# A change to a kernel

A Trainium2 kernel in raw Bass. Each change is traced through the code before it is run; then its result is given, and at the end why.

## The inputs

From the reference program:

~~~python
D_MODEL = 1024
BATCH = 1
SEQ = 512
DEPTH = 2
N_EVEN = (DEPTH + 1) // 2
N_ODD = DEPTH // 2
LRU_WIDTH = D_MODEL // 2
LRU_HEADS = 8
LRU_HEAD_DIM = LRU_WIDTH // LRU_HEADS
LRU_CONV = 4
LRU_C = 8.0
LRU_MIN_RAD = 0.9
LRU_MAX_RAD = 0.999
SC_WIDTH = D_MODEL // 2
SC_CONV = 3
EVEN_IN = 2 * LRU_WIDTH + 3 * SC_WIDTH
SGU_WIDTH = D_MODEL // 2
SGU_HEADS = 8
SGU_HEAD_DIM = SGU_WIDTH // SGU_HEADS
CHUNK = 128
FOX_HEADS = 8
FOX_HEAD_DIM = 64
FOX_WIDTH = FOX_HEADS * FOX_HEAD_DIM
Q_BLOCK = 128
ODD_IN = 2 * SGU_WIDTH + 3 * FOX_WIDTH + FOX_HEADS
D_FF = 2816
FFN_CONV = 3
EPS = 1e-6
DEPTH_2 = 1
GRID_W = 64
CTX_LEN = 256
N_MOD = 6
GDN_HEADS = 8
GDN_DK = 128
GDN_DV = 128
GDN_CONV = 5
GDN_CHUNK = 64
DT_MIN = 0.001
DT_MAX = 0.1
GDN_QKV_W = GDN_HEADS * (2 * GDN_DK + GDN_DV)
MLA_HEADS = 8
MLA_Q_LORA = 384
MLA_KV_LORA = 256
MLA_NOPE = 128
MLA_ROPE = 64
MLA_V = 128
MLA_QK = MLA_NOPE + MLA_ROPE
ROPE_THETA = 10000.0
ROPE_AXIS = MLA_ROPE // 2
ROPE_FREQS = ROPE_AXIS // 2
def setup_inputs(seed=0):
    out = dict(first_inputs(seed))
    for name, value in second_inputs(seed + 1).items():
        if name != "x":
            out[name + "_2"] = value
    return out
def setup_inputs(seed=0):
    import zlib
    import numpy as np
    out = dict(_drawn_inputs(seed))
    spreads = {}
    factors = {'lru_ba': 7.205,
     'lru_bx': 4.539,
     'sgu_norm': 5.094,
     'fox_bf': 4.632,
     'ctx_2': 3.003,
     'b_mod_2': 4.4,
     'norm_attn_2': 8.0,
     'norm_mlp_2': 27.013,
     'gdn_out_norm_2': 21.507,
     'mla_q_a_norm_2': 22.512,
     'mla_kv_a_norm_2': 28.595,
     'q_norm_2': 8.0,
     'k_norm_2': 21.948}
    for name, (base, spread) in spreads.items():
        noise = np.random.default_rng([zlib.crc32(name.encode()), seed]).standard_normal(out[name].shape)
        drawn = base * np.exp(spread * noise) if base else spread * noise
        out[name] = jnp.asarray(drawn.astype(out[name].dtype))
    for name, factor in factors.items():
        out[name] = (out[name] * factor).astype(out[name].dtype)
    return out
~~~

## The kernel

This version passes the check below. Parts that the changes do not touch are left out, as marked.

~~~python
from contextlib import ExitStack
import numpy as np
import concourse.bass as bass
from concourse import mybir
F32, F32R, BF16, U32 = mybir.dt.float32, mybir.dt.float32r, mybir.dt.bfloat16, mybir.dt.uint32
ACT = mybir.ActivationFunctionType
ALU = mybir.AluOpType
AX = mybir.AxisListType
P = 128
T = 512
TC = 256
D = 1024
KD = D // P
EPS = 1e-6
NT = T // P
# ... lines 16 to 24 left out
        self.sem = sem
        self.base = base
        self.total = 0
    def up(self, amount=1):
        self.total += amount
        return self.sem
    def count(self, n):
        return n + self.base
class Chain:
    def __init__(self, nc, ctx, name):
        self.sem = ctx.enter_context(nc.semaphore(name))
# ... lines 36 to 42 left out
    def up(self):
        if self.loop:
            self.j += 1
        else:
            self.n += 1
        return self.sem
    def now(self):
        return self.n if not self.loop else self.loop[0] * self.loop[1] + (self.n + self.j)
class Segment:
    def __init__(self, src, n, k, tiles, cols=None):
        self.src, self.n, self.k, self.tiles = src, n, k, tiles
# ... lines 54 to 62 left out
        self.parity, self.turn = parity, i
class Machine:
    def __init__(self, nc, ctx):
        self.nc, self.ctx = nc, ctx
        self.signals, self.idle, self.made = {}, [], 0
# ... lines 68 to 83 left out
        self.ident = sb("ident", [P, P])
        self.ones = sb("ones", [P, 1])
        self.cum = sb("cum", [P, 2, P])
        self.bar = sb("bar", [P, 2, P])
# ... lines 88 to 92 left out
        self.psum = ctx.enter_context(nc.psum_tensor("psum", [P, 8, 512], F32))
        self.raw_full = [ctx.enter_context(nc.semaphore(f"raw_full{s}")) for s in range(2)]
        self.hi_done = ctx.enter_context(nc.semaphore("hi_done"))
        self.lo_done = ctx.enter_context(nc.semaphore("lo_done"))
# ... lines 97 to 100 left out
    def sig(self, name):
        if name not in self.signals:
            if not self.idle:
                self.idle.append((self.ctx.enter_context(self.nc.semaphore(f"signal{self.made}")), 0))
                self.made += 1
            self.signals[name] = Signal(*self.idle.pop(0))
        return self.signals[name]
    def sem(self, name):
        return self.sig(name).sem
    def count(self, name, n):
        return self.sig(name).count(n)
    def up(self, name, amount=1):
        return self.sig(name).up(amount)
# ... lines 114 to 116 left out
    def at(self, offset, *shape):
        n = int(np.prod(shape))
        v = self.arena[:, offset:offset + n] if offset < ARENA else self.tail[:, offset - ARENA:offset - ARENA + n]
        if len(shape) == 2:
            v = v.rearrange("p (a b) -> p a b", b=shape[1])
        if len(shape) == 3:
            v = v.rearrange("p (a b c) -> p a b c", b=shape[1], c=shape[2])
        return v
    def rounded(self, view):
        rounded = self.rounded_names[view.tensor.name]
        ap = [[rounded.shape[1], P]] + [list(x) for x in view.ap][1:]
        return bass.AP(tensor=rounded, offset=view.offset, ap=ap)
# ... lines 129 to 134 left out
        self.ends = {seg.g0 + seg.n - 1 for seg in segments}
    def walk(self, eng, seg, body, chain=None, per_turn=0, head=2):
        pairs = max(0, (seg.n - 2 - head) // 2)
        if pairs < 2:
            pairs = 0
# ... lines 140 to 177 left out
    def dve_unit(self, dve, unit):
        if isinstance(unit.u, int) and unit.g in self.ends:
            self.kept_hi = unit
            return
        nxt = self.ahead(unit)
        if nxt:
            self.split_hi(dve, nxt[0], unit.slot, unit.use + 1)
# ... lines 185 to 220 left out
        self.made = made
# ... lines 222 to 242 left out
def split_in_place(m, dve, hi, lo, ready, times=1):
    dve.tensor_copy(m.rounded(hi), lo).then_inc(m.vchain.up(), 1)
    dve.wait_ge(m.vchain.sem, m.vchain.now())
    dve.tensor_tensor(m.rounded(lo), lo, m.rounded(hi).bitcast(F32), ALU.subtract).then_inc(ready.up(times), 1)
def rstd_pe_sums(m, pe, acc, cols, bank, sig="ssq"):
    for i in range(cols):
        last = pe.matmul(m.psum[:, bank, i:i + 1], acc[:, i * P:(i + 1) * P], m.ones[:, 0:1],
                         start=True, stop=True)
    last.then_inc(m.up(sig), 1)
def rstd_dve_mean(m, dve, psum, mean, scale, eps=EPS):
    dve.tensor_scalar(mean, psum, scale, eps, ALU.mult, ALU.add).then_inc(m.up("mean"), 1)
def rstd_pool(m, pool, mean, half, out, count, quiet=True):
# ... lines 255 to 269 left out
        last = pe.matmul(out(i), root[:, i:i + 1].broadcast_to([P, P]), m.ident[:, :],
                         start=True, stop=True)
    last.then_inc(m.up("spread"), 1)
S_MEAN, S_ROOT, S_TMP, S_HALF = 0, 6, 12, 18
def norm_stage_parts(m, acc, gain, xh, xl, shift=None, known=None, kept=True):
# ... lines 275 to 307 left out
    def act_part(act):
        for k in range(KD):
            act.wait_ge(m.sem("xnormed"), m.count("xnormed", k + 1))
            act.activation(m.rounded(xh[:, k, :]), xl[:, k, :], ACT.Identity,
                           bias=0.0 if shift is None else shift[:, k:k + 1]).then_inc(m.up("xhigh"), 1)
# ... lines 313 to 323 left out
def col(view, i):
    return view[:, i:i + 1] if isinstance(i, int) else view[:, bass.ds(i, 1)]
class Residual:
# ... lines 327 to 338 left out
        m, last = self.m, unit.u == self.seg.n - 1
# ... lines 340 to 349 left out
            dve.wait_ge(m.sem("done"), m.count("done", self.done0 + tile + 1))
# ... lines 351 to 362 left out
            act.wait_ge(m.sem("freed"), m.count("freed", self.freed0 + tile + 1))
# ... lines 364 to 375 left out
        dve.wait_ge(m.sem("done"), m.count("done", self.done0 + (tile + 1)))
# ... lines 377 to 384 left out
        act.wait_ge(m.sem("freed"), m.count("freed", self.freed0 + tile + 1))
# ... lines 386 to 390 left out
    def dve_unit(self, dve, unit):
        if self.norm and self.seg.tiles == 1:
            self.dve_single_unit(dve, unit)
            return
        if self.norm:
            self.dve_normed_unit(dve, unit)
            return
        m, tiles = self.m, self.seg.tiles
        dve.wait_ge(m.sem("done"), m.count("done", self.done0 + (unit.u + 1) * tiles))
        m.dve_unit(dve, unit)
        for t in range(tiles):
            tile = self.tile(unit, t)
            h = pick(m.h, tile)
            bank = m.psum[:, 2 * unit.slot + t, :]
            if self.scale is None:
                ins = dve.tensor_tensor(h, bank, h, ALU.add)
            else:
                ins = dve.scalar_tensor_tensor(h, bank, col(self.scale, tile), h, ALU.mult, ALU.add)
            ins.then_inc(m.up("freed", unit.turns), 1)
            if self.squares and not (isinstance(tile, int) and tile < 2):
                self.add_square(dve, tile - 1, unit, t)
# ... lines 412 to 439 left out
            act.wait_ge(m.sem("freed"), m.count("freed", self.freed0 + tile + 1))
# ... lines 441 to 468 left out
class RawNorm:
# ... lines 470 to 475 left out
    def act_high(self, act, k, turns=1):
        act.activation(self.m.rounded(pick(self.xh, k)), pick(self.m.h, k), ACT.Identity,
                       bias=0.0, scale=col(self.gain, k)).then_inc(self.m.up(self.high, turns), 1)
# ... lines 479 to 505 left out
class Modulation:
# ... lines 507 to 530 left out
    def dve_unit(self, dve, unit, half, up):
        self.dve_first(dve, unit, half, up)
        self.dve_second(dve, unit, half, up)
    def dve_first(self, dve, unit, half, up):
# ... lines 535 to 540 left out
        dve.scalar_tensor_tensor(tmp, buffer, 1.0, self.cond[:, 0, :], ALU.mult, ALU.mult,
                                 accum_out=col(self.sums, tile * 2)).then_inc(m.vchain.up(), 1)
    def dve_second(self, dve, unit, half, up):
# ... lines 544 to 547 left out
        dve.scalar_tensor_tensor(tmp, buffer, 1.0, self.cond[:, 1, :], ALU.mult, ALU.mult,
                                 accum_out=col(self.sums, tile * 2 + 1)).then_inc(m.up(used, unit.turns), 1)
        dve.wait_ge(m.sem(used), m.count(used, unit.u + 1))
ROW_AT, HELD = ARENA + T, 6
def ffn_stage(m, segs, gain, taps, mod, gained=None, then=None):
# ... lines 553 to 558 left out
    up = [Dense(m, s, lambda k: (xh[:, k, :], xl[:, k, :])) for s in (segs[0], segs[2])]
# ... lines 560 to 609 left out
                    pe.wait_ge(m.sem("freed"), m.count("freed", f0 + (unit.u - 1) * 2))
                else:
                    pe.wait_ge(m.sem("freed"), m.count("freed", f0 - 1 + unit.u))
# ... lines 613 to 615 left out
                    pe.wait_ge(m.sem("freed"), m.count("freed", f0 + 2 * U + unit.u - 1))
                else:
                    pe.wait_ge(m.sem("freed"), m.count("freed", f0 + 2 * U - 2 + 2 * unit.u))
# ... lines 619 to 622 left out
    def act(act):
# ... lines 624 to 629 left out
        for half in range(2):
            f0 = half * per_half
            def up_unit(unit):
                before = half * U + unit.u
                for t in range(2):
# ... lines 635 to 638 left out
                    act.activation(
                        tmp[:, unit.slot, t, :], m.psum[:, 2 * unit.slot + t, :], ACT.Identity,
                        bias=col(taps, c + 3), scale=col(taps, c + 2)).then_inc(m.up("tapped", unit.turns), 1)
                    if t == 0:
                        act.wait_ge(m.sem("done"), m.count("done", f0 + unit.u * 2 + 2))
                        act.wait_ge(m.hi_done, unit.g + 2)
                        m.act_unit(act, unit)
                act.wait_ge(m.sem("freed"), m.count("freed", f0 + unit.u * 2 + 1))
                gate = tmp[:, unit.slot, 0, :]
                act.activation(gate, gate, ACT.Silu).then_inc(m.up("silu", unit.turns), 1)
                act.wait_ge(m.sem("gated"), m.count("gated", before + 1))
# ... lines 650 to 672 left out
                    dve.wait_ge(m.sem("done"), m.count("done", f0 + unit.u * 2 + (t + 1)))
# ... lines 674 to 695 left out
                dve.wait_ge(m.sem("freed"), m.count("freed", f0 + unit.u * 2 + 2))
# ... lines 697 to 729 left out
def softplus_exp(m, act, mag, y, count=1):
    act.wait_ge(m.sem("magnitude"), m.count("magnitude", count))
    act.activation(y, mag, ACT.Exp, scale=-1.0).then_inc(m.up("decayed"), 1)
def softplus_sum(m, dve, x, y, z, acc, out, count=1, between=None):
# ... lines 734 to 757 left out
def lru_stage(m, seg_in, seg_out, v, gates_w, x, vectors, first, then):
# ... lines 759 to 761 left out
    yh, yl = m.at(16384, KD, T), m.at(20480, KD, T)
# ... lines 763 to 787 left out
    def pool(pool):
        pool.wait_ge(m.lo_done, 1)
# ... lines 790 to 796 left out
        freed = m.sig("freed")
# ... lines 798 to 821 left out
    def act(act):
# ... lines 823 to 834 left out
        us = units(seg_in)
        def tap(unit):
            for t in range(2):
                j = 2 * unit.u + t
                act.wait_ge(m.sem("freed"), m.count("freed", j + 1))
                act.activation(xc[:, j, :], xs[:, t, :], ACT.Identity,
                                                   bias=col(v["lru_conv_b"], j), scale=col(v["lru_conv_w"], 12 + j)).then_inc(m.up("tapped"), 1)
        def gelu(unit):
            for t in range(2):
                act.wait_ge(m.sem("freed"), m.count("freed", 2 * unit.u + t + 1))
                g = ga[:, 2 * (unit.u - 2) + t, :]
                act.activation(g, g, ACT.Gelu_apprx_tanh).then_inc(m.up("gelu"), 1)
        def gates(j):
            for g, b in enumerate(("lru_ba", "lru_bx")):
                act.wait_ge(m.sem("gates"), m.count("gates", 2 * j + g + 1))
                act.activation(lru[j % 2][g], m.psum[:, 4 + 2 * (j % 2) + g, :],
                                                    ACT.Sigmoid, bias=col(v[b], j)).then_inc(m.up("sigmoid"), 1)
        def decays(j):
            act.wait_ge(m.sem("sp8"), m.count("sp8", 1))
            act.wait_ge(m.sem("sigmoid"), m.count("sigmoid", 2 * j + 2))
            for g, f in ((2, ACT.Exp), (3, ACT.Tanh)):
# ... lines 856 to 860 left out
        def tap_b(j):
            act.wait_ge(m.sem("freed"), m.count("freed", 10 + 2 * j))
            act.activation(bv[:, j, :], cv[:, j, :], ACT.Identity,
                                                bias=col(v["sconv_b"], j), scale=col(v["sconv_w"], 8 + j)).then_inc(m.up("btapped"), 1)
# ... lines 865 to 875 left out
    def dve(dve):
# ... lines 877 to 881 left out
        dve.tensor_tensor(m.rounded(low), raw, m.rounded(high).bitcast(F32), ALU.subtract).then_inc(m.lo_done, 1)
# ... lines 883 to 893 left out
        us = units(seg_in)
        def begin(unit):
            dve.wait_ge(m.sem("done"), m.count("done", 2 * unit.u + 2))
            m.dve_unit(dve, unit)
        def scaled(unit, t, out):
            dve.tensor_tensor(out, bank(unit, t), rb, ALU.mult).then_inc(m.up("freed"), 1)
# ... lines 900 to 929 left out
        def recur(j):
# ... lines 931 to 934 left out
            dve.tensor_tensor_scan(yl[:, j, :], b[2], b[5], 0.0, ALU.mult, ALU.add).then_inc(m.up("hidden"), 1)
            dve.wait_ge(m.sem("hidden"), m.count("hidden", j + 1))
            dve.wait_ge(m.sem("gelu"), m.count("gelu", j + 1))
            dve.tensor_tensor(yl[:, j, :], yl[:, j, :], ga[:, j, :], ALU.mult).then_inc(c.up(), 1)
            dve.wait_ge(c.sem, c.now())
            split_in_place(m, dve, yh[:, j, :], yl[:, j, :], m.sig("yready"))
# ... lines 941 to 943 left out
            dve.tensor_tensor(ct[:, j % 2, :], bank(unit, 0), rb2, ALU.mult).then_inc(m.up("freed"), 1)
            dve.wait_ge(m.sem("freed"), m.count("freed", 2 * unit.u + 1))
            dve.tensor_tensor(cv[:, j, :], bank(unit, 1), ct[:, j % 2, :], ALU.mult).then_inc(m.up("freed"), 1)
# ... lines 947 to 970 left out
        for unit in us[8:]:
            begin(unit)
            for t in range(2):
                j = 2 * (unit.u - 8) + t
                dve.tensor_tensor(yl[:, 4 + j, :], bank(unit, t), bv[:, j, :], ALU.mult).then_inc(m.up("freed"), 1)
                dve.wait_ge(m.sem("freed"), m.count("freed", 16 + j + 1))
                split_in_place(m, dve, yh[:, 4 + j, :], yl[:, 4 + j, :], m.sig("yready"))
        for unit in units(seg_out):
            res.dve_unit(dve, unit)
        res.dve_end(dve)
    run_stage(m, dict(sp=sp, pe=pe, act=act, dve=dve, pool=pool))
Q_AT, K_AT, V_AT, U_AT, G_AT, F_AT = 8192, 10240, 12288, 14336, 24576, 26624
Y_AT = 16384
SGU_W_AT, SGU_B_AT, SGU_N_AT = 27136, 28160, 28672
SGU_END = 29184
HEADS, HD = 8, 64
def unrolled(seg):
    return [Unit(seg, u, u % 2, u // 2, 1) for u in range(seg.n)]
def pe_token_unit(m, pe, unit, halves, tiles=NT, between=None):
    pe.wait_ge(m.lo_done, unit.g + 1)
    w = unit.seg.cols
    for i in range(tiles):
        out = m.psum[:, 2 * unit.slot + i // 2, (i % 2) * w:(i % 2 + 1) * w]
        for k in range(unit.seg.k):
            wh, wl = [m.rounded(m.ring[:, part, unit.slot, k * w:(k + 1) * w]) for part in (1, 2)]
# ... lines 996 to 1003 left out
def odd_in_stage(m, seg_f, seg_in, v, loads):
    xh, xl = m.at(0, KD, T), m.at(4096, KD, T)
    q, k_, vt, u_, g_ = [m.at(a, 4, T) for a in (Q_AT, K_AT, V_AT, U_AT, G_AT)]
    fs = [m.at(SGU_END + T * i, T) for i in range(5)]
    gsq = m.at(SGU_END + 5 * T, 2, T)
    cums = m.at(F_AT, T)
# ... lines 1010 to 1016 left out
    us = unrolled(seg_f) + unrolled(seg_in)
    ends = lambda n: 1 + 2 * n
# ... lines 1019 to 1023 left out
    def pe(pe):
        def forget_unit(unit):
            pe.wait_ge(m.lo_done, unit.g + 1)
# ... lines 1027 to 1033 left out
        for n, unit in enumerate(us):
            if n == 2:
                pe.wait_ge(m.sem("freed"), m.count("freed", 1))
            elif n in (3, 4):
                pe.wait_ge(m.sem("gfreed"), m.count("gfreed", 2 * (n - 2)))
            elif n >= 5:
                pe.wait_ge(m.sem("freed"), m.count("freed", ends(n - 4)))
# ... lines 1041 to 1046 left out
    def act(act):
        act.activation(gsq[:, 0, :], m.h[:, KD - 1, :], ACT.Square).then_inc(m.up("normsquare"), 1)
        norm.act_high(act, KD - 1)
        def weights(n):
            act.wait_ge(m.sem("done"), m.count("done", ends(n)))
# ... lines 1052 to 1056 left out
        for n in (1, 2):
            weights(n)
            for t in range(2):
                act.wait_ge(m.sem("done"), m.count("done", ends(n - 1) + t + 1))
# ... lines 1061 to 1063 left out
                                         ACT.Gelu_apprx_tanh, scale=col(norm.root, 2 * t + i))
                ins.then_inc(m.up("gfreed"), 1)
        act.wait_ge(m.sem("gfreed"), m.count("gfreed", 4))
        for i in range(NT):
            if i >= 2:
                act.wait_ge(m.sem("gsummed"), m.count("gsummed", i - 1))
# ... lines 1070 to 1075 stand in the diff
            for t in range(2):
                j = 2 * (n - 9) + t
                act.wait_ge(m.sem("freed"), m.count("freed", ends(n - 3) + t + 1))
                act.activation(u_[:, j, :], u_[:, j, :], ACT.Gelu_apprx_tanh).then_inc(m.up("ugelu"), 1)
    def dve(dve):
# ... lines 1081 to 1088 stand in the diff
            dve.tensor_scalar(fs[0], fs[0], v["fox_bf"], -1.0, ALU.add, ALU.mult).then_inc(c.up(), 1)
            dve.wait_ge(c.sem, c.now())
            softplus_abs(m, dve, fs[0], fs[1])
        def decays():
            softplus_sum(m, dve, fs[0], fs[2], fs[3], fs[4], fs[1], between=lambda: begin(1))
            dve.memset(fs[4], 1.0).then_inc(c.up(), 1)
            dve.wait_ge(c.sem, c.now())
            dve.tensor_tensor_scan(cums, fs[4], fs[1], 0.0, ALU.mult, ALU.subtract).then_inc(c.up(), 1)
            dve.wait_ge(c.sem, c.now())
        def squares():
            for i in range(NT):
                dve.wait_ge(m.sem("gsquare"), m.count("gsquare", i + 1))
                dve.tensor_reduce(sums[:, 8 * i:8 * i + 8], gsq[:, i % 2, :].rearrange(
                    "p (a b) -> p a b", b=HD), AX.X, ALU.add).then_inc(m.up("gsummed"), 1)
            dve.wait_ge(m.sem("gsummed"), m.count("gsummed", NT))
            dve.tensor_scalar(mean, sums, 1.0 / HD, EPS, ALU.mult, ALU.add).then_inc(m.up("mean"), 1)
        def roots():
            dve.wait_ge(m.sem("root"), m.count("root", 2))
            rstd_newton(m, dve, mean, root, tmp, m.sig("rstd"))
            dve.wait_ge(m.sem("rstd"), m.count("rstd", 2))
        def normed(tiles):
            for i in tiles:
# ... lines 1111 to 1118 stand in the diff
                        m.up("freed"), 1)
                elif n in (5, 6):
                    dve.tensor_tensor(k_[:, 2 * (n - 5) + t, :], b, rb, ALU.mult).then_inc(m.up("freed"), 1)
                elif n in (7, 8):
                    o = (n - 7) * 256
                    for i in range(2):
                        ins = dve.tensor_scalar(vt[:, 2 * t + i, o:o + 256], b[:, 256 * i:256 * i + 256],
                                                col(norm.root, 2 * t + i), None, ALU.mult)
                    ins.then_inc(m.up("freed"), 1)
                else:
                    dve.tensor_tensor(u_[:, 2 * (n - 9) + t, :], b, rb, ALU.mult).then_inc(m.up("freed"), 1)
# ... lines 1130 to 1138 left out
        begin(0)
        forget_gates()
        decays()
        begin(2)
        squares()
# ... lines 1144 to 1154 stand in the diff
        for n, unit in enumerate(us):
            m.pool_unit(pool, unit)
            if n == 5:
                w = m.at(SGU_W_AT, 8, P)
                pool.wait_ge(m.sem("loaded"), m.count("loaded", 16 * len(loads)))
                for h in range(0, 8, 2):
                    pool.tensor_tensor(w[:, h:h + 2, :], w[:, h:h + 2, :], m.cum[:, 0:1, :].broadcast_to([P, 2, P]),
                                       ALU.mult).then_inc(m.up("masked"), 1)
# ... lines 1163 to 1310 stand in the diff
    b = v["b_mod"][:, tiles].rearrange("p (a b) -> p a b", b=1).broadcast_to([P, tiles.stop - tiles.start, 2])
    dve.tensor_tensor(m.mods[:, tiles, :], m.mods[:, tiles, :], b, ALU.add).then_inc(m.vchain.up(), 1)
    dve.wait_ge(m.vchain.sem, m.vchain.now())
def odd_out_stage(m, seg, v, ctx):
    yh, yl = m.at(Y_AT, KD, T), m.at(Y_AT + 4096, KD, T)
    dense = Dense(m, seg, lambda k: (yh[:, k, :], yl[:, k, :]))
    res = Residual(m, seg, 0, 0, 0, True, sq_at=8192,
                   norm=RawNorm(m, m.at(ACC_AT, T), v["ffn_norm1"], m.at(0, KD, T), m.at(4096, KD, T), tag="next"))
    us = unrolled(seg)
# ... lines 1320 to 1330 left out
                pe.wait_ge(m.sem("freed"), m.count("freed", 2 * (unit.u - 1)))
# ... lines 1332 to 1339 left out
    def act(act):
# ... lines 1341 to 1347 left out
        for k in range(KD):
            act.wait_ge(m.sem("cnormed"), m.count("cnormed", k + 1))
            act.activation(xc[:, k, :], xc[:, k, :], ACT.Identity, bias=m.mods[:, k, 1:2]).then_inc(m.up("cshifted"), 1)
        for unit in us[2:]:
            res.act_unit(act, unit)
    def dve(dve):
        m.dve_kept(dve)
        add_bias(m, dve, v, slice(0, MODS_READY))
# ... lines 1356 to 1360 left out
        res.dve_unit(dve, us[0])
# ... lines 1362 to 1364 left out
        rstd_newton(m, dve, mean, root, tmp, m.sig("rstd"))
        res.dve_unit(dve, us[1])
# ... lines 1367 to 1370 left out
        for unit in us[2:]:
            res.dve_unit(dve, unit)
# ... lines 1373 to 1379 left out
TA = T + TC
NA = TA // P
XN_AT = 18432
O_AT = 24576
CTX = slice(T, TA)
# ... lines 1385 to 1396 left out
SCAN_TILES = [[4, 5, 0, 1, 2, 3], [5, 4, 3, 2, 1, 0]]
# ... lines 1398 to 1419 left out
class FirstStep:
# ... lines 1421 to 1424 left out
    def pe_gram(self, pe, d):
        n = SCAN_TILES[d][0]
        k = slice(n * P, (n + 1) * P)
# ... lines 1428 to 1431 left out
    def act_decay(self, act, d):
        m = self.m
        act.wait_ge(m.sem("barred"), m.count("barred", d + 1))
        for h in range(GH):
            e = self.e[d][:, h, :]
            last = act.activation(e, e, ACT.Exp, bias=scan_gcol(m, self.group, NEG_GC, SCAN_TILES[d][0], d, h))
        last.then_inc(m.up("firstexp"), 1)
def round_xn(m, act, xh):
    xn = m.at(XN_AT, KD, TA)
    for k in range(KD):
        act.activation(m.rounded(xh[:, k, :]), xn[:, k, :], ACT.Copy).then_inc(m.up("xhigh"), 1)
def split_xn(m, dve, xh, xl):
    xn = m.at(XN_AT, KD, TA)
    for k in range(KD):
        hi, lo = m.rounded(xh[:, k, :]), m.rounded(xl[:, k, :])
        dve.wait_ge(m.sem("xhigh"), m.count("xhigh", k + 1))
        dve.tensor_tensor(lo, xn[:, k, :], hi.bitcast(F32), ALU.subtract).then_inc(m.up("xready"), 1)
def pe_wide_unit(m, pe, unit, halves, wide, ready=False):
    pe.wait_ge(m.lo_done, unit.g + 1)
    if ready:
        for k in range(unit.seg.k):
            pe.wait_ge(m.sem("xready"), m.count("xready", k + 1))
            for t in range(unit.seg.tiles):
                o = k * unit.seg.cols + t * P
                w = [m.ring[:, part, unit.slot, o:o + P] for part in (1, 2)]
# ... lines 1457 to 1461 left out
    for t in range(unit.seg.tiles):
        for cols, out in ((slice(0, T), m.psum[:, 2 * unit.slot + t, :]),
# ... lines 1464 to 1466 left out
            for k in range(unit.seg.k):
                o = k * unit.seg.cols + t * P
                w = [m.ring[:, part, unit.slot, o:o + P] for part in (1, 2)]
                last = m.product(pe, out, w, [x[:, cols] for x in halves(k)], k == 0, k == unit.seg.k - 1)
        last.then_inc(m.up("done"), 1)
ROOT2 = slice(272, 276)
ACC2_AT, SQ2_AT, R1_AT = 31744, 0, 24576
class SecondNorm:
# ... lines 1475 to 1483 left out
    def pe_sums(self, pe):
        m = self.m
        for j, acc in enumerate((m.at(ACC_AT, T), m.at(ACC2_AT, T))):
# ... lines 1487 to 1501 left out
    def act_context(self, act):
        m = self.m
        for k in range(KD):
            act.activation(m.rounded(self.xh[:, k, CTX]), self.xc[:, k, :], ACT.Copy).then_inc(m.up("chigh"), 1)
    def act(self, act):
        m = self.m
        for k in range(KD):
            x = self.xn[:, k, 0:T]
            act.wait_ge(m.sem("xnormed"), m.count("xnormed", k + 1))
            act.activation(x, x, ACT.Identity, bias=m.mods[:, k, 0:1]).then_inc(m.up("xshifted"), 1)
            act.wait_ge(m.sem("xshifted"), m.count("xshifted", k + 1))
            act.activation(m.rounded(self.xh[:, k, 0:T]), x, ACT.Copy).then_inc(m.up("xhigh"), 1)
            if k == 1:
                act.wait_ge(m.sem("spread"), m.count("spread", 2))
                act.activation(self.r1row, m.psum[:, self.b1, :], ACT.Copy).then_inc(m.up("r1row"), 1)
    def dve(self, dve):
        m, c = self.m, self.m.vchain
        hi = lambda k, cols: m.rounded(self.xh[:, k, cols]).bitcast(F32)
        def context(k):
            dve.wait_ge(m.sem("chigh"), m.count("chigh", k + 1))
            dve.tensor_tensor(m.rounded(self.xl[:, k, CTX]), self.xc[:, k, :], hi(k, CTX), ALU.subtract).then_inc(
                m.up("cready"), 1)
        def low(k):
            dve.wait_ge(m.sem("xhigh"), m.count("xhigh", k + 1))
            dve.tensor_tensor(m.rounded(self.xl[:, k, 0:T]), self.xn[:, k, 0:T], hi(k, slice(0, T)),
                              ALU.subtract).then_inc(m.up("xready"), 1)
# ... lines 1528 to 1536 left out
        rstd_newton(m, dve, self.mean, self.r1, self.tmp, m.sig("rstd"))
# ... lines 1538 to 1565 left out
def gdn_in_stage(m, seg, seg_bd, v, group, gc_rows):
# ... lines 1567 to 1569 left out
    us = unrolled(seg)
# ... lines 1571 to 1591 left out
    def pe(pe):
# ... lines 1593 to 1597 left out
        def rows(k, i):
            out = m.psum[0:32, 6, :] if i == 0 else m.psum[0:32, 7, TC:2 * TC]
            return one(bd, out, k, spans(1)[i], k * 32, 32)
        def turn(src, n, bank):
            for h in range(GH):
                last = pe.transpose(m.psum[:, bank, h * P:(h + 1) * P], src[:, h, nt(n)], m.ident[:, :])
            last.then_inc(m.up("turned"), 1)
# ... lines 1605 to 1626 left out
                pe.wait_ge(m.sem("freed"), m.count("freed", 9))
# ... lines 1628 to 1672 left out
                pe.wait_ge(m.sem("freed"), m.count("freed", 2 * (unit.u - 1)))
# ... lines 1674 to 1701 left out
    def act(act):
# ... lines 1703 to 1711 left out
        def tap(unit, t):
            part = parts[unit.u]
            h = 2 * (unit.u % 2) + t
            w = part * 8 + GH * group + h
            act.wait_ge(m.sem("done"), m.count("done", 2 * unit.u + (2 if part else t + 1)))
# ... lines 1717 to 1720 left out
            act.wait_ge(m.sem("freed"), m.count("freed", 2 * unit.u + t + 1))
# ... lines 1722 to 1725 left out
            act.wait_ge(m.sem("turned"), m.count("turned", j + 1))
# ... lines 1727 to 1767 left out
    def dve(dve):
# ... lines 1769 to 1771 left out
            dve.wait_ge(m.sem("done"), m.count("done", 2 * unit.u + 2))
            m.dve_unit(dve, unit)
        def taps_of(unit, t):
            part = parts[unit.u]
# ... lines 1776 to 1835 left out
        def turned():
            dve.wait_ge(m.sem("gcturned"), m.count("gcturned", 1))
            dve.tensor_copy(gc_t, m.psum[0:96, 7, 0:P]).then_inc(m.up("gcrows"), 1)
            dve.wait_ge(m.sem("edec"), m.count("edec", 3))
            dve.tensor_scalar(cols(NEG_EG), cols(NEG_EG), -1.0, None, ALU.mult).then_inc(c.up(), 1)
            dve.wait_ge(c.sem, c.now())
# ... lines 1842 to 1899 left out
        sp.wait_ge(m.sem("turned"), m.count("turned", 2 * NA))
# ... lines 1901 to 1906 left out
def gdn_scan_stage(m, group, gc_rows):
# ... lines 1908 to 1915 left out
        at = places[12 * d:12 * d + 12]
# ... lines 1917 to 1923 left out
    tiles = SCAN_TILES
# ... lines 1925 to 1929 left out
    sem = lambda name, d: m.sem(f"{name}{d}")
    count = lambda name, d, n: m.count(f"{name}{d}", n)
    up = lambda name, d, amount=1: m.up(f"{name}{d}", amount)
# ... lines 1933 to 1960 left out
    def pe(pe):
        def heads(d, f, name):
            for h in range(GH):
                last = f(h)
            last.then_inc(up(name, d), 1)
# ... lines 1966 to 2280 left out
            n, old, new = tiles[d][t], B[d]["S"][t % 2], B[d]["S"][(t + 1) % 2]
# ... lines 2282 to 2358 left out
QK_N, ROPE = 128, 64
# ... lines 2360 to 2371 left out
        self.rows = [m.at(OUT_ROW_AT + T * g, T) for g in range(2)]
# ... lines 2373 to 2402 left out
            pe.wait_ge(m.sem("freed"), m.count("freed", 4))
# ... lines 2404 to 2434 left out
def mla_in_stage(m, seg, v, loads):
# ... lines 2436 to 2444 left out
    us = unrolled(seg)
# ... lines 2446 to 2470 left out
        last = us[2]
        pe.wait_ge(m.sem("freed"), m.count("freed", 2))
# ... lines 2473 to 2497 left out
            act.wait_ge(m.sem("freed"), m.count("freed", n + 1))
# ... lines 2499 to 2503 left out
    def dve(dve):
        c = m.vchain
        def evict(unit):
            dve.wait_ge(m.sem("done"), m.count("done", 2 * unit.u + 2))
            m.dve_unit(dve, unit)
            for t in range(2):
                n = 2 * unit.u + t
                ins = dve.tensor_copy(outs[n][:, 0:T], m.psum[:, 2 * unit.slot + t, :])
                if wide[n]:
                    ins.then_inc(c.up(), 1)
                    ins = dve.tensor_copy(outs[n][:, CTX], m.psum[:, 4 + unit.slot, t * TC:(t + 1) * TC])
                ins.then_inc(m.up("freed"), 1)
# ... lines 2516 to 2558 left out
        dve.wait_ge(m.sem("done"), m.count("done", 5))
        dve.tensor_copy(outs[4][:, 0:T], m.psum[:, 2 * us[2].slot, :]).then_inc(c.up(), 1)
        q_low(2)
        dve.wait_ge(m.sem("done"), m.count("done", 6))
# ... lines 2563 to 2565 left out
            dve.tensor_copy(outs[4 + t][:, CTX], m.psum[:, 4 + us[2].slot, t * TC:(t + 1) * TC]).then_inc(m.up("freed"), 1)
# ... lines 2567 to 2576 left out
        at = lambda o, n: [m.at(12288 + 2816 * p + o, n) for p in range(2)]
# ... lines 2578 to 2580 left out
def mla_heads_stage(m, segs, v, k_rows):
# ... lines 2582 to 2593 left out
    us = [u for s in segs for u in unrolled(s)]
    rows = lambda i: qrow[:, i * P:(i + 1) * P] if i < NT else krow[:, (i - NT) * P:(i - NT + 1) * P]
# ... lines 2596 to 2600 left out
    def pe(pe):
# ... lines 2602 to 2627 left out
        def turn(j):
            pe.wait_ge(m.sem("freed"), m.count("freed", 9 + j))
            if j == 0:
                pe.wait_ge(m.sem("krturned"), m.count("krturned", 1))
            if j:
                pe.wait_ge(m.sem("rotcopied"), m.count("rotcopied", j))
            pe.matmul(m.psum[:, 6, :], m.at(ROT_AT, P), qr[:, j, :], start=True, stop=True).then_inc(m.up("rotated"), 1)
# ... lines 2635 to 2726 left out
    def dve(dve):
# ... lines 2728 to 2782 left out
        for n, unit in enumerate(us):
# ... lines 2784 to 2802 left out
            k_ = kind(n)
# ... lines 2804 to 2879 left out
def mla_attend_stage(m, k_rows, value_unit):
# ... lines 2881 to 2884 left out
    pr = [m.at(32768 + TA * i, TA) for i in range(3)]
    pt = [m.at(a, NA, P) for a in (29440, 30720)]
    root = m.small[:, 24 + 80:24 + 160]
    negmax, total = m.small[:, 184:216], m.small[:, 216:248]
    flat = m.psum[:, :, :].rearrange("p a b -> p (a b)")
    steps = [(h, b) for h in range(8) for b in range(NT)]
# ... lines 2891 to 2893 left out
    turned = lambda h: slice(ROPE * (h % 2), ROPE * (h % 2) + ROPE)
# ... lines 2895 to 2901 left out
    def pe(pe):
# ... lines 2903 to 2920 left out
        def turn(i):
            pe.wait_ge(m.sem("normed"), m.count("normed", i + 1))
            if i:
                pe.wait_ge(m.sem("ptcopied"), m.count("ptcopied", i))
            for j in range(NA):
                last = pe.transpose(flat[:, 2048 + j * P:2048 + (j + 1) * P], pr[i % 3][:, j * P:(j + 1) * P],
                                    m.ident[:, :])
            last.then_inc(m.up("turned"), 1)
        def values(i):
            h, b = steps[i]
            pe.wait_ge(m.sem("ptcopied"), m.count("ptcopied", i + 1))
            if b == 0 and h >= 2:
                pe.wait_ge(m.sem("attended"), m.count("attended", h - 1))
            for j in range(NA):
                last = pe.matmul(m.psum[:, 6 + h % 2, b * P:(b + 1) * P], va[:, j, h * P:(h + 1) * P],
                                 pt[i % 2][:, j, :], start=j == 0, stop=j == NA - 1)
            last.then_inc(m.up("valued"), 1)
# ... lines 2938 to 3577 left out
~~~

## The check

Each version is built for the chip and then run in the instruction-level simulator with its race detector on. The run must end, and the outputs must be finite and agree with the reference within bounds. A version can fail by a data race, a semaphore race, a deadlock, NaN or inf, wrong values, a read of memory that it has not written, or a refusal by the build. The simulator fills memory that was never written with NaN and refuses most reads of bytes that still belong to an earlier tile.

## Change 1, to the kernel above

~~~diff
--- before.py
+++ after.py
@@ -1070,6 +1070,9 @@
             act.activation(gsq[:, i % 2, :], g_[:, i, :], ACT.Square).then_inc(m.up("gsquare"), 1)
         for n in range(3, 9):
             weights(n)
+        act.wait_ge(m.sem("freed"), m.count("freed", ends(4)))
+        for out, x in zip(fox_short(m), (m.ident[:, :], m.bar[:, 1, :])):
+            act.activation(out, x, ACT.Copy).then_inc(m.up("shortened"), 1)
         for n in (9, 10):
             if n == 9:
                 weights(n)
@@ -1081,8 +1084,6 @@
         c = m.vchain
         def begin(n):
             dve.wait_ge(m.sem("done"), m.count("done", ends(n)))
-            if n == len(us) - 1:
-                m.dve_unit(dve, us[n])
         def forget_gates():
             dve.tensor_tensor(fs[0], bank(us[0], 0), rb, ALU.mult).then_inc(m.up("freed"), 1)
             dve.wait_ge(m.sem("freed"), m.count("freed", 1))
@@ -1111,8 +1112,8 @@
                 g3 = g_[:, i, :].rearrange("p (a b) -> p a b", b=HD)
                 r3 = root[:, 8 * i:8 * i + 8].rearrange("p (a b) -> p a b", b=1).broadcast_to([P, 8, HD])
                 dve.tensor_tensor(g3, g3, r3, ALU.mult).then_inc(c.up(), 1)
-        def evict(n):
-            for t in range(2):
+        def evict(n, tiles=range(2)):
+            for t in tiles:
                 b = bank(us[n], t)
                 if n in (3, 4):
                     dve.scalar_tensor_tensor(q[:, 2 * (n - 3) + t, :], b, HD ** -0.5, rb, ALU.mult, ALU.mult).then_inc(
@@ -1144,11 +1145,16 @@
         begin(3)
         evict(3)
         roots()
-        for n in range(4, 11):
+        for n in range(4, 10):
             begin(n)
             evict(n)
             if n in (4, 5):
                 normed(range(2 * n - 8, 2 * n - 6))
+        fox_rows(m, dve, v, cums, 0)
+        m.dve_unit(dve, us[10])
+        for t in range(2):
+            dve.wait_ge(m.sem("done"), m.count("done", ends(9) + t + 1))
+            evict(10, (t,))
     def pool(pool):
         m.pool_kept(pool)
         norm.pool_root(pool)
@@ -1163,148 +1169,186 @@
             if n == 2:
                 pool.wait_ge(m.sem("halves"), m.count("halves", 1))
                 rstd_pool(m, pool, mean, half, root, 2)
+        pool.wait_ge(m.sem("freed"), m.count("freed", ends(4)))
+        pool.wait_ge(m.lo_done, us[9].g + 3)
+        for h in range(2):
+            fox_head_rows(m, pool, q, k_, h)
+        fox_rows(m, pool, v, cums, 1)
     run_stage(m, dict(sp=sp, pe=pe, act=act, dve=dve, pool=pool))
-def fox_rows(m, engine, v, dec, cums, h, made):
-    rs = slice(HD - HD * (h % 2), 2 * HD - HD * (h % 2))
+def fox_decays(m, j):
+    return m.at(0 if j % 2 else SGU_END, 2, 2, T)
+def fox_head_rows(m, pool, q, k_, h):
+    rs, dec = slice(HD * (h % 2), HD * (h % 2) + HD), fox_decays(m, h // 2)
+    for part, x in enumerate((q, k_)):
+        pool.tensor_copy(dec[rs, h % 2, part, :], x[rs, h // 2, :]).then_inc(m.up("headrows"), 1)
+def fox_rows(m, engine, v, cums, h):
+    rs, dec = slice(HD - HD * (h % 2), 2 * HD - HD * (h % 2)), fox_decays(m, h // 2)
     sel = v["fox_select"][rs, :]
     for part in range(2):
         engine.tensor_scalar(dec[rs, h % 2, part, :], cums[rs, :], col(sel, part), col(sel, 2 + part * HEADS + h),
-                             ALU.mult, ALU.add).then_inc(m.up(made), 1)
+                             ALU.mult, ALU.add).then_inc(m.up("decrows"), 1)
+FOX_SHORT_AT = SGU_END + 4 * T
+def fox_short(m):
+    return [m.at(FOX_SHORT_AT + i * P // 2, P // 2).bitcast(BF16) for i in range(2)]
 def fox_stage(m, v):
     q, k_, vt, u_, g_ = [m.at(a, 4, T) for a in (Q_AT, K_AT, V_AT, U_AT, G_AT)]
     yh, yl = m.at(Y_AT, KD, T), m.at(Y_AT + 4096, KD, T)
     cums = m.at(F_AT, T)
-    dec = m.at(0, 2, 2, T)
-    pr = m.at(2048, 4, T)
-    pt = m.at(4096, 2, NT, P)
-    score_bank = (0, 1, 6)
+    PRS, PTS = 6, 4
+    pr = m.at(2048, PRS, T)
+    pt = m.at(2048 + PRS * T, PTS, NT, P)
+    score_bank = (0, 1, 6, 7)
+    value_bank = lambda j: 4 + j % 2
+    mix_bank = lambda j: 5 - j % 2
     negmax, total = m.small[:, 64:96], m.small[:, 96:128]
     w, bias = m.at(SGU_W_AT, 8, P), m.at(SGU_B_AT, 4, P)
-    steps = [(h, b) for h in range(HEADS) for b in range(NT)]
-    n = len(steps)
+    short_unit, short_bar = fox_short(m)
+    pairs = HEADS // 2
+    steps = [(j, b) for j in range(pairs) for b in range(NT)]
+    items = [(2 * j + p, b) for j, b in steps for p in range(2)]
+    n = len(items)
     def pe(pe):
         def scores(i):
-            h, b = steps[i]
+            h, b = items[i]
             width = P * (b + 1)
-            out = m.psum[:, score_bank[i % 3], 0:width]
-            if i >= 3:
-                pe.wait_ge(m.sem("exped"), m.count("exped", i - 2))
-            if b == 0:
-                if h:
-                    pe.wait_ge(m.sem("decrows"), m.count("decrows", 2 * h))
-                else:
-                    pe.wait_ge(m.sem("firstrows"), m.count("firstrows", 2))
-                pe.wait_ge(m.sem("headrows"), m.count("headrows", 2 * h + 2))
+            dec = fox_decays(m, h // 2)
+            out = m.psum[:, score_bank[i % 4], 0:width]
+            if i >= 4:
+                pe.wait_ge(m.sem("exped"), m.count("exped", i - 3))
+            if b == 0 and h >= 2:
+                pe.wait_ge(m.sem("headrows"), m.count("headrows", 2 * (h - 1)))
+                pe.wait_ge(m.sem("decrows"), m.count("decrows", 2 * (h - 1)))
             qs = slice(b * P, (b + 1) * P)
             pe.matmul(out, dec[:, h % 2, 0, qs], dec[:, h % 2, 1, 0:width], start=True, stop=False)
-            pe.matmul(out[:, b * P:width], m.ident[:, :], m.bar[:, 1, :], start=False, stop=True).then_inc(m.up("scored"), 1)
+            pe.matmul(out[:, b * P:width], short_unit, short_bar, start=False, stop=True).then_inc(m.up("scored"), 1)
         def turn(i):
-            h, b = steps[i]
+            h, b = items[i]
             pe.wait_ge(m.sem("normed"), m.count("normed", i + 1))
             if i >= 2:
                 pe.wait_ge(m.sem("ptcopied"), m.count("ptcopied", i - 1))
             for j in range(b + 1):
-                last = pe.transpose(m.psum[:, 2 + i % 2, j * P:(j + 1) * P], pr[:, i % 4, j * P:(j + 1) * P],
+                last = pe.transpose(m.psum[:, 2 + i % 2, j * P:(j + 1) * P], pr[:, i % PRS, j * P:(j + 1) * P],
                                     m.ident[:, :])
             last.then_inc(m.up("turned"), 1)
-        def values(i):
-            h, b = steps[i]
-            pe.wait_ge(m.sem("ptcopied"), m.count("ptcopied", i + 1))
-            if h % 2 == 0 and b == 0 and h >= 4:
-                pe.wait_ge(m.sem("attended"), m.count("attended", h // 2 - 1))
-            o = HD * (h % 2)
-            for j in range(b + 1):
-                last = pe.matmul(m.psum[o:o + HD, 4 + (h // 2) % 2, b * P:(b + 1) * P],
-                                 vt[:, j, h * HD:(h + 1) * HD], pt[:, i % 2, j, :], start=j == 0, stop=j == b)
+        def values(s):
+            j, b = steps[s]
+            pe.wait_ge(m.sem("ptcopied"), m.count("ptcopied", 2 * s + 2))
+            if b == 0 and j:
+                pe.wait_ge(m.sem("mixread"), m.count("mixread", j))
+            for c in range(b + 1):
+                for p in range(2):
+                    h, o = 2 * j + p, HD * p
+                    last = pe.matmul(m.psum[o:o + HD, value_bank(j), b * P:(b + 1) * P],
+                                     vt[:, c, h * HD:(h + 1) * HD], pt[:, (2 * s + p) % PTS, c, :],
+                                     start=c == 0, stop=c == b)
             last.then_inc(m.up("valued"), 1)
         def mix(j):
             if j:
-                pe.wait_ge(m.sem("mixread"), m.count("mixread", j))
-            for h in (2 * j, 2 * j + 1):
-                o = HD * (h % 2)
-                for c in range(NT):
-                    last = pe.matmul(m.psum[o:o + HD, 7, c * P:(c + 1) * P],
+                pe.wait_ge(m.sem("attended"), m.count("attended", j))
+            for c in range(NT):
+                for h in (2 * j, 2 * j + 1):
+                    o = HD * (h % 2)
+                    last = pe.matmul(m.psum[o:o + HD, mix_bank(j), c * P:(c + 1) * P],
                                      g_[:, c, h * HD:(h + 1) * HD], w[:, h, :], start=True, stop=True)
             last.then_inc(m.up("mixed"), 1)
-        for i in range(n + 4):
+        for i in range(n + 5):
             if i < n:
                 scores(i)
-            if i % 8 == 2 and i < n:
+            if i % 8 == 6 and i < n:
                 mix(i // 8)
-            if 3 <= i <= n + 2:
-                turn(i - 3)
-            if i >= 4:
-                values(i - 4)
+            if 4 <= i < n + 4:
+                turn(i - 4)
+            if i >= 6 and i % 2 == 0:
+                values(i // 2 - 3)
     def act(act):
-        for i in range(n + 3):
+        def exponent(i):
+            width = P * (items[i][1] + 1)
+            act.wait_ge(m.sem("maxed"), m.count("maxed", i + 1))
+            if i >= PRS:
+                act.wait_ge(m.sem("turned"), m.count("turned", i - PRS + 1))
+            act.activation(pr[:, i % PRS, 0:width], m.psum[:, score_bank[i % 4], 0:width], ACT.Exp,
+                           bias=col(negmax, i), accum_out=col(total, i)).then_inc(m.up("exped"), 1)
+        def turned(x):
+            b = items[x][1]
+            act.wait_ge(m.sem("turned"), m.count("turned", x + 1))
+            if x >= PTS:
+                act.wait_ge(m.sem("valued"), m.count("valued", x // 2 - 1))
+            act.activation(pt[:, x % PTS, 0:b + 1, :], m.psum[:, 2 + x % 2, 0:P * (b + 1)].rearrange(
+                "p (a b) -> p a b", b=P), ACT.Copy).then_inc(m.up("ptcopied"), 1)
+        def mix_high(j):
+            act.wait_ge(m.sem("gated"), m.count("gated", j + 1))
+            act.activation(m.rounded(yh[:, j, :]), yl[:, j, :], ACT.Copy).then_inc(m.up("mixhigh"), 1)
+        def head_high(j):
+            act.wait_ge(m.sem("valued"), m.count("valued", NT * (j + 1)))
+            act.activation(m.rounded(yh[:, 4 + j, :]), m.psum[:, value_bank(j), :], ACT.Copy).then_inc(m.up("headhigh"), 1)
+        for i in range(n + 6):
             if i < n:
-                h, b = steps[i]
-                width = P * (b + 1)
-                act.wait_ge(m.sem("maxed"), m.count("maxed", i + 1))
-                if i >= 4:
-                    act.wait_ge(m.sem("turned"), m.count("turned", i - 3))
-                act.activation(pr[:, i % 4, 0:width], m.psum[:, score_bank[i % 3], 0:width], ACT.Exp,
-                                                  bias=col(negmax, i), accum_out=col(total, i)).then_inc(m.up("exped"), 1)
-            if i >= 3:
-                x = i - 3
-                b = steps[x][1]
-                act.wait_ge(m.sem("turned"), m.count("turned", x + 1))
-                if x >= 2:
-                    act.wait_ge(m.sem("valued"), m.count("valued", x - 1))
-                act.activation(
-                    pt[:, x % 2, 0:b + 1, :], m.psum[:, 2 + x % 2, 0:P * (b + 1)].rearrange(
-                        "p (a b) -> p a b", b=P), ACT.Copy).then_inc(m.up("ptcopied"), 1)
+                exponent(i)
+            if 4 <= i < n + 4:
+                turned(i - 4)
+            if i >= 9 and (i - 9) % 8 == 0:
+                mix_high((i - 9) // 8)
+            if i >= 13 and (i - 13) % 8 == 0:
+                head_high((i - 13) // 8)
     def dve(dve):
         c = m.vchain
-        def rows(h):
-            fox_rows(m, dve, v, dec, cums, h, "firstrows")
         def maxes(i):
-            b = steps[i][1]
+            b = items[i][1]
             dve.wait_ge(m.sem("scored"), m.count("scored", i + 1))
-            dve.tensor_reduce(col(negmax, i), m.psum[:, score_bank[i % 3], 0:P * (b + 1)], AX.X, ALU.max,
+            dve.tensor_reduce(col(negmax, i), m.psum[:, score_bank[i % 4], 0:P * (b + 1)], AX.X, ALU.max,
                                                  negate=True).then_inc(m.up("maxed"), 1)
         def norms(i):
-            b = steps[i][1]
+            b = items[i][1]
             dve.wait_ge(m.sem("exped"), m.count("exped", i + 1))
             dve.reciprocal(col(total, i), col(total, i)).then_inc(c.up(), 1)
             dve.wait_ge(c.sem, c.now())
-            dve.tensor_scalar(pr[:, i % 4, 0:P * (b + 1)], pr[:, i % 4, 0:P * (b + 1)],
+            dve.tensor_scalar(pr[:, i % PRS, 0:P * (b + 1)], pr[:, i % PRS, 0:P * (b + 1)],
                                                   col(total, i), None, ALU.mult).then_inc(m.up("normed"), 1)
         def mixes(j):
             dve.wait_ge(m.sem("mixed"), m.count("mixed", j + 1))
-            t = yl[:, j, :]
-            dve.scalar_tensor_tensor(t.rearrange("p (a b) -> p a b", b=P),
-                                     m.psum[:, 7, :].rearrange("p (a b) -> p a b", b=P), col(v["sgu_norm"], j),
+            dve.scalar_tensor_tensor(yl[:, j, :].rearrange("p (a b) -> p a b", b=P),
+                                     m.psum[:, mix_bank(j), :].rearrange("p (a b) -> p a b", b=P), col(v["sgu_norm"], j),
                                      bias[:, j:j + 1, :].broadcast_to([P, NT, P]), ALU.mult, ALU.add).then_inc(
                                          m.up("mixread"), 1)
-            dve.wait_ge(m.sem("mixread"), m.count("mixread", j + 1))
-            dve.tensor_tensor(t, t, u_[:, j, :], ALU.mult).then_inc(c.up(), 1)
-            dve.wait_ge(c.sem, c.now())
-            split_in_place(m, dve, yh[:, j, :], t, m.sig("yready"))
-        def heads(j):
-            dve.wait_ge(m.sem("valued"), m.count("valued", 8 * (j + 1)))
-            dve.tensor_copy(yl[:, 4 + j, :], m.psum[:, 4 + j % 2, :]).then_inc(m.up("attended"), 1)
-            dve.wait_ge(m.sem("attended"), m.count("attended", j + 1))
-            split_in_place(m, dve, yh[:, 4 + j, :], yl[:, 4 + j, :], m.sig("yready"))
-        rows(0)
-        for i in range(n + 5):
+        def head_low(j):
+            dve.wait_ge(m.sem("headhigh"), m.count("headhigh", j + 1))
+            dve.tensor_tensor(m.rounded(yl[:, 4 + j, :]), m.psum[:, value_bank(j), :],
+                              m.rounded(yh[:, 4 + j, :]).bitcast(F32), ALU.subtract).then_inc(m.up("attended"), 1)
+        for i in range(n + 6):
             if i < n:
                 maxes(i)
             if 2 <= i <= n + 1:
                 norms(i - 2)
-            if i % 8 == 5 and i < n:
+            if i % 8 == 7 and i < n:
                 mixes(i // 8)
-            if i >= 12 and (i - 12) % 8 == 0:
-                heads((i - 12) // 8)
+            if i >= 13 and (i - 13) % 8 == 0:
+                head_low((i - 13) // 8)
     def pool(pool):
-        for h in range(HEADS):
-            if h >= 2:
-                pool.wait_ge(m.sem("scored"), m.count("scored", 4 * (h - 1)))
-            rs = slice(HD * (h % 2), HD * (h % 2) + HD)
-            for part, x in enumerate((q, k_)):
-                pool.tensor_copy(dec[rs, h % 2, part, :], x[rs, h // 2, :]).then_inc(m.up("headrows"), 1)
-            if h:
-                fox_rows(m, pool, v, dec, cums, h, "decrows")
+        def pair_rows(j):
+            if j >= 2:
+                pool.wait_ge(m.sem("scored"), m.count("scored", 8 * (j - 1)))
+                pool.wait_ge(m.sem("gated"), m.count("gated", j - 1))
+            for h in (2 * j, 2 * j + 1):
+                fox_head_rows(m, pool, q, k_, h)
+                fox_rows(m, pool, v, cums, h)
+        def gated(j):
+            t = yl[:, j, :]
+            pool.wait_ge(m.sem("mixread"), m.count("mixread", j + 1))
+            pool.wait_ge(m.sem("decrows"), m.count("decrows", 4 * min(j + 1, pairs - 1)))
+            pool.tensor_tensor(t, t, u_[:, j, :], ALU.mult).then_inc(m.up("gated"), 1)
+        def mix_low(j):
+            t = yl[:, j, :]
+            pool.wait_ge(m.sem("mixhigh"), m.count("mixhigh", j + 1))
+            pool.wait_ge(m.sem("gated"), m.count("gated", j + 1))
+            pool.wait_ge(m.sem("decrows"), m.count("decrows", 4 * min(j + 2, pairs - 1)))
+            pool.tensor_tensor(m.rounded(t), t, m.rounded(yh[:, j, :]).bitcast(F32), ALU.subtract).then_inc(
+                m.up("mixlow"), 1)
+        pair_rows(1)
+        for j in range(pairs):
+            gated(j)
+            if j + 2 < pairs:
+                pair_rows(j + 2)
+            mix_low(j)
     run_stage(m, dict(sp=lambda e: None, pe=pe, act=act, dve=dve, pool=pool))
 CTX_AT, MODS_READY = SCAN_AT, 16
 def add_bias(m, dve, v, tiles):
~~~

### Trace

**Step 1. Inventory.**
- odd_in `act`: waits `freed` at `ends(4)`, then writes two bf16 blocks from `m.ident` and `m.bar[:, 1, :]`.
- odd_in `dve`: `m.dve_unit` leaves `begin`; `evict` takes `tiles`; unit 10 is evicted per tile, after `fox_rows(..., 0)`.
- odd_in `pool`: two waits, then head rows 0 and 1 and decay rows 1.
- Helpers: `fox_decays` alternates SGU_END and 0; new `fox_head_rows`; `fox_short`.
- fox_stage: heads interleaved in pairs, four score banks, `PRS` 6, `PTS` 4, value and mix banks swapping over 4 and 5. The gate multiply and its low part move to Pool, and the high parts to ScalarE.

**Step 2. Space.** Even `dec` is 29184..31232, exactly `fs[0]` to `fs[3]`. The short blocks are 64 words each, 31232..31360, inside `fs[4]`. `gsq` starts at 31744. In fox_stage odd `dec` is 0..2048, `pr` 2048..5120, `pt` 5120..7168, and q starts at 8192. `cums` 26624..27136, `w` to 28160 and `bias` to 28672 are clear of these. `negmax` and `total` have 32 columns for 32 items. Nothing live overlaps.

**Step 3. Are the `fs` rows dead when overwritten?** `freed` is 1 after the forget unit and gains 2 per unit from 3 on, so 9 means units 3 to 6 are out: q and k complete. The scan reading `fs[4]` and `fs[1]` ends in `dve.wait_ge(c.sem, c.now())` before unit 3's eviction. ScalarE's exponent is an input to that chain. ScalarE and Pool both wait for 9, so `cums`, q, k and dead `fs` are all ordered. VectorE's own `fox_rows` follows the same chain.

**Step 4. Do the writers of `dec` collide?** VectorE, h=0: partitions 64..127 of `fs[0]`, `fs[1]`. Pool head 0: partitions 0..63 of the same. Pool head 1: 64..127 of `fs[2]`, `fs[3]`; Pool decay row 1: 0..63. All are disjoint. `decrows` is raised there by two engines, but no printed line of that stage waits on it. Every stage counts `freed` from 1 again through `Signal.base`, so the names restart. The body of `run_stage` is left out; `u_`, last written by ScalarE there and read in the next stage, is given no printed wait either.

**Step 5. Is `fox_select` loaded for its earlier reader?** VectorE takes `v["fox_bf"]` from the same `v` with no printed load wait. Whether `fox_select` belongs to `loads` is left out. Pool waits `loaded` at n=5; VectorE's read has no printed wait on it. This remains an unseen dependence.

**Step 6. Unit 10.** `m.dve_unit(dve, us[10])` meets `unit.g in self.ends`, stores `kept_hi` and returns without an instruction, so dropping its wait is harmless. The waits are `done` 19+1 and 19+2. PE writes the second tile into the next bank while the first is read, so no bank is shared. The per-tile increment is in a left-out line; units 1 and 2 use the same per-tile form. `freed` becomes 16 and 17, the values ScalarE waits for at n=10.

**Step 7. Pool's `lo_done` wait.** PE's unit g needs g+1, so `us[9].g + 3` asks for the low part of the unit two past us[9]. `ahead(us[9])` should be that unit; only us[10]'s successor is kept. ScalarE reaches `weights(9)` after its wait for 9, which depends on no new Pool work. Pool's splitting body is left out, but the count matches.

**Step 8. Short operands.** ScalarE converts fp32 to bf16; the matmul has both operands bf16 and fp32 output. The first matmul starts the bank's group over the whole width, the second adds to a subrange. The identity is exact in bf16, and a mask needs only magnitude. The value of `bar` is left out; bf16 keeps fp32's exponent range.

**Step 9. Scores and exponentials.** Item i has pair i//8, block (i%8)//2, head parity i%2. Item 4 reuses bank 0 and waits `exped` 1, which also implies its maximum was read. Item 8 is head 2: `headrows` 2, `decrows` 2. Item 9 is head 3: 4 and 4. Item 24 is head 6: 10 and 10; Pool's pairs 1 and 2 give 8, and head 6 makes 10. Pair 2 overwrites pair 0 after `scored` 8, pair 3 overwrites pair 1 after 16. `pr`: item 6 waits `turned` 1; item 31 waits 26, item 25. These match.

**Step 10. Turned probabilities.** Turn x waits `ptcopied` x-1, item x-2, the bank's last reader. Copy x=4 waits `valued` 1, step 0, reader of slots 0 and 1; x=31 waits 14, step 13, items 26 and 27. The last `values(15)` is at i=36, inside 37 trips.

**Step 11. Banks 4 and 5.** mix(0) uses 5 and values 0 to 3 use 4. mix(1) at i=14 goes to 4 after `attended` 1; values(4) goes to 5 after `mixread` 1. The last pair swaps likewise. Can ScalarE and VectorE read bank 4 together? `head_low` waits `headhigh`. Two value groups are open at once, at partitions 0..63 and 64..127. The Trainium skill's PSUM page clears bits per bank and written quadrant, and calls groups in different quadrants independent, so neither start harms the other.

**Step 12. Can the queues form a cycle?** mix(1) at PE trip 14 needs `head_low(0)` at VectorE trip 13, which needs ScalarE trip 13, which needs `valued` 4 from PE trip 12 and turn(9) from trip 13. All are earlier. `mix_high(0)` at ScalarE trip 9 needs `gated` 1, from `mixread` 1 at VectorE trip 7 and PE trip 6. Pool issues pair 1, gated 0, pair 2 (`scored` 8), low 0 (`mixhigh` 1), gated 1, pair 3, low 1. Each `decrows` wait, 4, 8, 12, 12, is already issued by Pool itself; the total is 12. The last trips, `mix_high(3)` at 33 and the head parts at 37, are within 38.

**Step 13. Pool's arithmetic.** `t` comes from VectorE's PSUM read and `mixread`, so Pool touches only SBUF. ScalarE reads `t` before Pool rounds over it: `mixhigh` orders that, and `gated` orders Pool's own read after write. Outputs are high plus low as before. `head_low` has one PSUM and one SBUF input, which is legal.

**Step 14. Weighing.** No printed line yields a fault. The riskiest new access is the reuse of the `fs` rows inside odd_in, closed by `m.count("freed", ends(4))` behind the scan's chain wait. The remaining doubt is the load of `fox_select` and the left-out split code. The forecast is that the version passes.

Verdict before the run: it passes the check (chance of passing: 80 in 100).

### Result

The version passed the check. It also gave the right result on a Trainium2 chip.

## Why change 1 passed

A near version failed with a data race:

~~~text
RaceCondition: Serialization hazard (Pool instruction with Q7 core 4 reading SBUF partitions 64-79 then Pool instruction with Q7 core 0 reading SBUF partitions 64-79): the earlier instruction is Pool instruction #263 and engine Pool is only synchronized with Pool instructions through #255 when the current instruction issues; two Q7 cores both reading, or both writing, the same 16 SBUF partitions at the same time can corrupt data and hang the Pool engine (seen on trn2 hardware). Make the Pool engine wait for the earlier instruction's completion before it issues the current one.
Earlier instruction:
[cut]
~~~

From that version to this one:

~~~diff
--- before.py
+++ after.py
@@ -1171,4 +1171,5 @@
                 rstd_pool(m, pool, mean, half, root, 2)
         pool.wait_ge(m.sem("freed"), m.count("freed", ends(4)))
+        pool.wait_ge(m.lo_done, us[9].g + 3)
         for h in range(2):
             fox_head_rows(m, pool, q, k_, h)
@@ -1327,4 +1328,5 @@
             if j >= 2:
                 pool.wait_ge(m.sem("scored"), m.count("scored", 8 * (j - 1)))
+                pool.wait_ge(m.sem("gated"), m.count("gated", j - 1))
             for h in (2 * j, 2 * j + 1):
                 fox_head_rows(m, pool, q, k_, h)
@@ -1333,4 +1335,5 @@
             t = yl[:, j, :]
             pool.wait_ge(m.sem("mixread"), m.count("mixread", j + 1))
+            pool.wait_ge(m.sem("decrows"), m.count("decrows", 4 * min(j + 1, pairs - 1)))
             pool.tensor_tensor(t, t, u_[:, j, :], ALU.mult).then_inc(m.up("gated"), 1)
         def mix_low(j):
@@ -1338,4 +1341,5 @@
             pool.wait_ge(m.sem("mixhigh"), m.count("mixhigh", j + 1))
             pool.wait_ge(m.sem("gated"), m.count("gated", j + 1))
+            pool.wait_ge(m.sem("decrows"), m.count("decrows", 4 * min(j + 2, pairs - 1)))
             pool.tensor_tensor(m.rounded(t), t, m.rounded(yh[:, j, :]).bitcast(F32), ALU.subtract).then_inc(
                 m.up("mixlow"), 1)
~~~

The weak place is Pool's mix of full-width and half-tile instructions. By the message, two Q7 cores must not read, or both write, the same 16 SBUF partitions at once. Cores count from the operand's start: core 4 reads partitions 64-79 of a full tile, while core 0 reads them in an operand that starts at 64.

`fox_head_rows` and `fox_rows` start at 0 or 64 and span 64 partitions, so they use cores 0 to 3. `gated` and `mix_low` span all 128. The Trainium skill's GPSIMD page says consecutive Pool instructions are no barrier between cores.

The near version's message shows a full-width read followed by one starting at 64. It does not name the code pair. Likely it is Pool's weight split against `fox_head_rows(m, pool, q, k_, 1)`, which `pool.wait_ge(m.lo_done, us[9].g + 3)` now orders; the split's body is left out. `gated` before `pair_rows` has the same shape and is held by `m.count("gated", j - 1)`. The two `decrows` waits order the reverse switch, half to full: 4, 8, 12, 12 before `gated` and 8, 12, 12, 12 before `mix_low`. Removing any one wait alone: not run.

The trace in hindsight. The forecast was right, but its reasons only partly reach the risk. Step 7 met the `lo_done` wait and step 12 the `decrows` waits, yet both tested only whether they can be met, never what they order. Step 12 lists only the `gated` values; `mix_low` waits for 8, 12, 12, 12, also met. Step 13 checked data order on Pool, not which cores share partitions. Step 14 ranked the `fs` reuse as riskiest, which the near version's message does not bear out.

Steps 4, 5, 7 and 8 leaned on left-out lines: the stage boundary, the load of `fox_select`, `ahead` and the split, and `bar`. The pass settles these for this version's result, not each mechanism.

To carry over. When a change puts half-tile Pool instructions starting at partition 64 beside full-width ones, check for a completion wait at each switch in both directions, even where no data is shared.
